# Token-mixing block, product-key expert layer, gated embedding injection, final norm

A Trainium2 kernel in Tile, and a series of changes to it. Each change is traced through the code, then its result is given.

The kernel takes 1,024 tokens in groups of two 128-token tiles: `mix_in` and `mix_out` build the mixed hidden rows, and `choose` and `select` pick 128 experts with softmax gates for each token. Tiles 1 to 4 get a dense gate table in `Wd`, built by one-hot matmuls in the generator `gate_table`, whose pieces `fill()` places between the projections. Tile 0 computes its activated weights early with `u_step` and scatters those into its own table, while tiles 5 to 7 gather expert rows by indirect DMA. `dense()` then streams all experts through TensorE as high and low F32R parts and adds into `accA`; `experts` handles the gathered tiles with VectorE accumulating in PSUM; `back_in` and `back_out` finish every tile. Tile pools with a fixed number of slots for each tag hold the buffers, and the waits derived from reads, writes and slot releases order the engines.

## The inputs

The reference program's inputs, by name, type and shape:

~~~text
x: float32 [1, 1024, 1024]
p: float32 [1, 1, 1024, 256]
g_mix: float32 [1, 1024]
w_in: float32 [1, 1024, 2304]
conv_a_w: float32 [1, 31, 384]
conv_a_b: float32 [1, 384]
ln_a_g: float32 [1, 384]
ln_a_b: float32 [1, 384]
conv_b_w: float32 [1, 3, 256]
ln_c_g: float32 [1, 384]
ln_c_b: float32 [1, 384]
w_s: float32 [1, 6, 128, 128]
b_s: float32 [1, 6, 128]
w_out: float32 [1, 1024, 1024]
g_ffn: float32 [1, 1024]
w_q: float32 [1, 1024, 2048]
sub_keys: float32 [1, 8, 2, 128, 128]
expert_u: float32 [1, 16384, 1024]
expert_v: float32 [1, 16384, 1024]
g_ple: float32 [1, 1024]
w_pe: float32 [1, 256, 1024]
w_pg: float32 [1, 1024, 1024]
g_final: float32 [1024]
~~~

## The kernel

This version passes the check below.

~~~python
from contextlib import ExitStack
import concourse.bass as bass
import concourse.tile as tile
from concourse import mybir
from concourse._compat import with_exitstack
from concourse.masks import make_identity
F32 = mybir.dt.float32
F32R = mybir.dt.float32r
BF = mybir.dt.bfloat16
I32 = mybir.dt.int32
U32 = mybir.dt.uint32
AF = mybir.ActivationFunctionType
OP = mybir.AluOpType
AX = mybir.AxisListType
P = 128
D = 1024
S = 1024
EPS = 1e-6
NEG = -3.4028234663852886e38
NH = 8
K = 16
@with_exitstack
def trunk(ctx: ExitStack, tc: tile.TileContext, x, pT, w_inF, w_inV, chan, ln_c, w_sT, b_s, w_out, g_row,
          w_q, skT, expert_u, expert_uT, expert_v, w_pe, w_pg, out):
    nc = tc.nc
    const = ctx.enter_context(tc.tile_pool(name="const", bufs=1))
    small = ctx.enter_context(tc.tile_pool(name="small", bufs=4))
    pick = ctx.enter_context(tc.tile_pool(name="pick", bufs=3))
    dram = ctx.enter_context(tc.tile_pool(name="dram", bufs=1, space=bass.MemoryType.DRAM))
    def row_const(pool, name, src, i, n):
        t = pool.tile([P, n], F32, name=name)
        nc.sync.dma_start(t, bass.AP(tensor=src.tensor, offset=src.offset + i * n, ap=[[0, P], [1, n]]))
        return t
    ident = const.tile([P, P], F32, name="ident")
    make_identity(nc, ident)
    half = const.tile([P, 8], F32, name="half")
    nc.vector.memset(half, -0.5)
    eps = const.tile([P, 1], F32, name="eps")
    nc.vector.memset(eps, EPS)
    ch = const.tile([P, chan.shape[1]], F32, name="ch")
    nc.sync.dma_start(ch, chan)
    o = 93
    conv_a_b, ln_a_g, ln_a_b = ch[:, o:o + 3], ch[:, o + 3:o + 6], ch[:, o + 6:o + 9]
    conv_b_w = ch[:, o + 9:o + 15]
    g_mix, g_ple = ch[:, o + 15:o + 23], ch[:, o + 23:o + 31]
    g_ffn = row_const(const, "g_ffn", g_row, 0, D)
    rB = const.tile([P, 8], F32, name="rB")
    UAT, GAT, RATE = 6, 6, 3
    FG, BG = 3, 5
    DENSE = (1, 2, 3, 4)
    MIXED = 0
    GATHER = (5, 6, 7)
    UE, WR = 1, 8
    NA = len(DENSE)
    TABLE = DENSE + (MIXED,)
    NT = len(TABLE)
    h1d = [dram.tile([P, D], F32, name=f"h1d{t}") for t in range(8)]
    h2d = {t: dram.tile([P, D], F32, name=f"h2d{t}") for t in GATHER}
    nTd = dram.tile([P, 8, NA * P], F32, name="nTd")
    TG = 32
    Wd = {t: dram.tile([P, P // TG, P, TG], F32, name=f"Wd{t}") for t in TABLE}
    fctx = ExitStack()
    work = fctx.enter_context(tc.tile_pool(name="work", bufs=2))
    gath = fctx.enter_context(tc.tile_pool(name="gathF", bufs=FG))
    group = fctx.enter_context(tc.tile_pool(name="group", bufs=1))
    wstream = fctx.enter_context(tc.tile_pool(name="wstream", bufs=2))
    rowp = fctx.enter_context(tc.tile_pool(name="rowp", bufs=2))
    fconst = fctx.enter_context(tc.tile_pool(name="fconst", bufs=1))
    wbp = fctx.enter_context(tc.tile_pool(name="wbp", bufs=2))
    psum = fctx.enter_context(tc.tile_pool(name="psum", bufs=2, space=bass.MemoryType.PSUM))
    blk = fconst.tile([P, P], F32, name="blk")
    iota = fconst.tile([P, P], F32, name="iota")
    nc.gpsimd.iota(iota, pattern=[[1, P]], base=0, channel_multiplier=0, allow_small_or_imprecise_dtypes=True)
    iotaP = psum.tile([P, P], F32, name="iotaP", bufs=1)
    nc.vector.tensor_copy(iotaP, iota)
    nc.vector.memset(blk, 0.0)
    nc.vector.memset(blk[0:64, 0:64], 1.0 / 64)
    nc.vector.memset(blk[64:128, 64:128], 1.0 / 64)
    HB = 4
    iota16 = fconst.tile([P, K, HB * K], BF, name="iota16")
    nc.gpsimd.iota(iota16, pattern=[[1, K], [0, HB * K]], base=0, channel_multiplier=0,
                   allow_small_or_imprecise_dtypes=True)
    lnc = fconst.tile([P, 2, 384], F32, name="lnc")
    nc.sync.dma_start(lnc, bass.AP(tensor=ln_c.tensor, offset=ln_c.offset, ap=[[0, P], [384, 2], [1, 384]]))
    wsT = fconst.tile([P, 6, P], F32, name="wsT")
    nc.sync.dma_start(wsT, w_sT)
    nc.vector.memset(wsT[64:128, :, 0:64], 0.0)
    bs = fconst.tile([P, 3, P], F32, name="bs")
    for h in range(2):
        nc.sync.dma_start(bs[h * 64:h * 64 + 64],
                          bass.AP(tensor=b_s.tensor, offset=b_s.offset + h * P, ap=[[0, 64], [2 * P, 3], [1, P]]))
    halo_a = fconst.tile([P, 3, 30], F32, name="halo_a")
    nc.vector.memset(halo_a, 0.0)
    halo_b = fconst.tile([P, 2, 2], F32, name="halo_b")
    nc.vector.memset(halo_b, 0.0)
    def rms(h, junk, tag, r=None, eng=nc.vector):
        ss = small.tile([P, 2], F32, name="ss" + tag)
        nc.scalar.activation(junk, h, AF.Square, accum_out=ss[:, 0:1])
        eng.tensor_scalar(ss[:, 1:2], ss[:, 0:1], 1.0 / D, EPS, op0=OP.mult, op1=OP.add)
        if r is None:
            r = small.tile([P, 1], F32, name="r" + tag)
        nc.gpsimd.tensor_tensor(r, ss[:, 1:2], half[:, 0:1], op=OP.pow)
        return r
    def transpose_rows(dst, src, g=None, tag="mm"):
        for c0 in range(0, 8, 4):
            pt = psum.tile([P, 4, P], F32, name=tag)
            for c in range(4):
                nc.tensor.transpose(pt[:, c], src[:, (c0 + c) * P:(c0 + c + 1) * P], ident)
            if g is None:
                nc.scalar.copy(dst[:, c0:c0 + 4], pt)
            else:
                for c in range(4):
                    nc.scalar.activation(dst[:, c0 + c], pt[:, c], AF.Copy, scale=g[:, c0 + c:c0 + c + 1])
    picks, keys, weights = {}, {}, {}
    def mix_in(t0, nt):
        T = nt * P
        aT = group.tile([P, 8, T], F32, name="aT")
        for t in range(nt):
            a = rowp.tile([P, D], F32, name="a")
            nc.sync.dma_start(a, x[(t0 + t) * P:(t0 + t + 1) * P])
            r = rms(a, rowp.tile([P, D], BF, name="junk1", bufs=1), "1")
            nc.scalar.activation(a, a, AF.Copy, scale=r)
            transpose_rows(aT[:, :, t * P:(t + 1) * P], a, g_mix, tag="z")
        yT = group.tile([P, 8, T], F32, name="yT")
        def zchunks(*js):
            pz = psum.tile([P, 2, T], F32, name="z")
            for i, j in enumerate(js):
                w = wstream.tile([P, 8, P], F32, name="w1", bufs=2)
                nc.sync.dma_start(w, w_inF[j])
                for c in range(8):
                    nc.tensor.matmul(pz[:, i], w[:, c], aT[:, c], start=c == 0, stop=c == 7)
            return [pz[:, i] for i in range(len(js))]
        yas, accs = [], []
        for j in range(3):
            pg, pv = zchunks(3 + j, j)
            sg = work.tile([P, T], F32, name="sg")
            nc.scalar.activation(sg, pg, AF.Sigmoid)
            ya = work.tile([P, 30 + T], F32, name="ya", bufs=3)
            nc.scalar.copy(ya[:, 0:30], halo_a[:, j])
            nc.vector.tensor_mul(ya[:, 30:], pv, sg)
            nc.scalar.copy(halo_a[:, j], ya[:, T:T + 30])
            yas.append(ya)
        for j in range(3):
            acc = work.tile([P, T], F32, name="cacc", bufs=3)
            nc.scalar.activation(acc, yas[j][:, 0:T], AF.Identity, scale=ch[:, j * 31:j * 31 + 1],
                                 bias=conv_a_b[:, j:j + 1])
            accs.append(acc)
        for k in range(1, 31):
            for j in range(3):
                nc.vector.scalar_tensor_tensor(accs[j], yas[j][:, k:k + T], ch[:, j * 31 + k:j * 31 + k + 1],
                                               accs[j], op0=OP.mult, op1=OP.add)
        for j in range(2):
            pc, px = zchunks(8 + j, 10 + j)
            cg = work.tile([P, T], F32, name="sg")
            nc.scalar.copy(cg, pc)
            m = work.tile([P, 2 + T], F32, name="mb")
            nc.scalar.copy(m[:, 0:2], halo_b[:, j])
            nc.vector.tensor_mul(m[:, 2:], px, cg)
            nc.scalar.copy(halo_b[:, j], m[:, T:T + 2])
            acc = work.tile([P, T], F32, name="bacc")
            nc.scalar.activation(acc, m[:, 0:T], AF.Copy, scale=conv_b_w[:, j * 3:j * 3 + 1])
            for k in range(1, 3):
                nc.vector.scalar_tensor_tensor(acc, m[:, k:k + T], conv_b_w[:, j * 3 + k:j * 3 + k + 1], acc,
                                               op0=OP.mult, op1=OP.add)
            pb, = zchunks(6 + j)
            nc.vector.tensor_mul(yT[:, 3 + j], pb, acc)
        vn = group.tile([P, nt, 384], F32, name="vn")
        for s in range(3):
            wv = wstream.tile([P, 8, P], F32, name="w1", bufs=2)
            nc.sync.dma_start(wv, w_inV[s])
            for t in range(nt):
                pv = psum.tile([P, 2, 64], F32, name="z")
                for c in range(8):
                    nc.tensor.matmul(pv, aT[:, c, t * P:(t + 1) * P], wv[:, c], start=c == 0, stop=c == 7)
                nc.scalar.copy(vn[:, t, s * P:s * P + P], pv.rearrange("p h c -> p (h c)"))
        for t in range(nt):
            st = small.tile([P, 4, 6], F32, name="st")
            vc = vn[:, t].rearrange("p (h c) -> p h c", h=6)
            nc.vector.tensor_reduce(st[:, 0], vc, axis=AX.X, op=OP.add)
            nc.vector.tensor_scalar(st[:, 1], st[:, 0], 1.0 / 64, None, op0=OP.mult)
            nc.vector.tensor_sub(vc, vc, st[:, 1, :, None].to_broadcast([P, 6, 64]))
            sq = work.tile([P, 6, 64], F32, name="vsq", bufs=1)
            nc.scalar.activation(sq, vc, AF.Square)
            nc.vector.tensor_reduce(st[:, 2], sq, axis=AX.X, op=OP.add)
            nc.vector.tensor_scalar(st[:, 3], st[:, 2], 1.0 / 64, EPS, op0=OP.mult, op1=OP.add)
            rv = small.tile([P, 6], F32, name="rv")
            nc.gpsimd.tensor_tensor(rv, st[:, 3], half[:, 0:6], op=OP.pow)
            nc.vector.tensor_mul(vc, vc, rv[:, :, None].to_broadcast([P, 6, 64]))
            nc.vector.tensor_mul(vn[:, t], vn[:, t], lnc[:, 0])
            nc.vector.tensor_add(vn[:, t], vn[:, t], lnc[:, 1])
        for js in ((0, 1), (2,)):
            for j, pu in zip(js, zchunks(*[12 + j for j in js])):
                u = work.tile([P, nt, P], F32, name="sg")
                nc.scalar.copy(u.rearrange("p a b -> p (a b)"), pu)
                pm = psum.tile([P, nt, P], F32, name="z")
                for t in range(nt):
                    for h in range(2):
                        hh = 2 * j + h
                        nc.tensor.matmul(pm[h * 64:h * 64 + 64, t], vn[:, t, hh * 64:hh * 64 + 64], wsT[:, hh],
                                         start=True, stop=True)
                mx = work.tile([P, nt, P], F32, name="bacc")
                nc.vector.tensor_add(mx, pm, bs[:, j:j + 1].to_broadcast([P, nt, P]))
                nc.vector.tensor_mul(yT[:, 5 + j].rearrange("p (a b) -> p a b", a=nt), mx, u)
        for j in range(3):
            acc = accs[j]
            pm = psum.tile([P, 2, T], F32, name="z")
            nc.tensor.matmul(pm[:, 0], blk, acc, start=True, stop=True)
            xc = work.tile([P, T], F32, name="xc")
            nc.vector.tensor_sub(xc, acc, pm[:, 0])
            sq = work.tile([P, T], F32, name="csq")
            nc.scalar.activation(sq, xc, AF.Square)
            nc.tensor.matmul(pm[:, 1], blk, sq, start=True, stop=True)
            rs = work.tile([P, T], F32, name="csq")
            nc.scalar.activation(rs, pm[:, 1], AF.Sqrt, bias=eps)
            nc.vector.reciprocal(rs, rs)
            nc.vector.tensor_mul(xc, xc, rs)
            nc.scalar.activation(yT[:, j], xc, AF.Silu, bias=ln_a_b[:, j:j + 1], scale=ln_a_g[:, j:j + 1])
        return yT
    def mix_out(t0, nt, yT):
        T = nt * P
        nT = group.tile([P, 8, T], F32, name="nT")
        hs = rowp.tile([P, nt, D], F32, name="h", bufs=1)
        nc.sync.dma_start(hs, x[t0 * P:(t0 + nt) * P].rearrange("(t p) d -> p t d", p=P))
        for s in range(8):
            w = wstream.tile([P, 8, P], F32, name="wo", bufs=2)
            nc.sync.dma_start(w, w_out[s])
            po = psum.tile([P, nt, P], F32, name="mm")
            for t in range(nt):
                for c in range(8):
                    nc.tensor.matmul(po[:, t], yT[:, c, t * P:(t + 1) * P], w[:, c], start=c == 0, stop=c == 7)
            h = hs[:, :, s * P:s * P + P]
            nc.vector.tensor_add(h, po, h)
            fill()
        for t in range(nt):
            h = hs[:, t]
            nc.sync.dma_start(h1d[t0 + t], h)
            r = rms(h, rowp.tile([P, D], BF, name="junk2", bufs=1), "2", rB[:, t0 + t:t0 + t + 1])
            nc.vector.scalar_tensor_tensor(h, h, r, g_ffn, op0=OP.mult, op1=OP.mult)
            transpose_rows(nT[:, :, t * P:(t + 1) * P], h)
        own = [t for t in range(nt) if t0 + t in DENSE]
        if own:
            a0 = DENSE.index(t0 + own[0]) * P
            nc.sync.dma_start(nTd[:, :, a0:a0 + len(own) * P], nT[:, :, own[0] * P:(own[-1] + 1) * P])
        return nT
    def choose(t0, nt, nT):
        T = nt * P
        top = []
        for t in range(nt):
            tv = work.tile([P, 2, NH, K], F32, name="tv")
            ti = work.tile([P, 2, NH, K], U32, name="ti")
            top.append((tv, ti))
        for h in range(NH):
            pq = psum.tile([P, 2, T], F32, name="mm")
            sk = wstream.tile([P, 2, P], F32, name="sk", bufs=2)
            nc.sync.dma_start(sk, skT[:, 2 * h:2 * h + 2])
            for side in range(2):
                w = wstream.tile([P, 8, P], F32, name="w3", bufs=2)
                nc.sync.dma_start(w, w_q[2 * h + side])
                for c in range(8):
                    nc.tensor.matmul(pq[:, side], w[:, c], nT[:, c], start=c == 0, stop=c == 7)
            q = work.tile([P, 2, T], F32, name="q", bufs=1)
            nc.scalar.copy(q, pq)
            ps = psum.tile([P, nt, 2, P], F32, name="mm")
            s = work.tile([P, nt, 2, P], F32, name="s")
            for t in range(nt):
                for side in range(2):
                    nc.tensor.matmul(ps[:, t, side], q[:, side, t * P:(t + 1) * P], sk[:, side],
                                     start=True, stop=True)
            nc.scalar.copy(s, ps)
            for t in range(nt):
                tv, ti = top[t]
                for side in range(2):
                    top16(tv[:, side, h], ti[:, side, h], s[:, t, side])
            fill()
        for t in range(nt):
            picks[t0 + t] = select(t0 + t, *top[t])
    filler, n_gt = [], [0]
    def fill():
        for _ in range(RATE):
            while filler:
                if next(filler[0], None) is None:
                    filler.pop(0)
                    continue
                break
    def top16(v, i, s):
        nc.vector.max(v[:, 0:8], s)
        nc.vector.max_index(i[:, 0:8], v[:, 0:8], s)
        s2 = work.tile([P, s.shape[1]], F32, name="s2", bufs=4)
        nc.vector.match_replace(s2, v[:, 0:8], s, NEG)
        nc.vector.max(v[:, 8:16], s2)
        nc.vector.max_index(i[:, 8:16], v[:, 8:16], s2)
    def select(t, tv, ti):
        cand = work.tile([P, NH, 80], F32, name="cand", bufs=1)
        v1, v2 = tv[:, 0], tv[:, 1]
        nc.vector.tensor_add(cand[:, :, 0:16], v1[:, :, 0:1].to_broadcast([P, NH, 16]), v2)
        nc.vector.tensor_add(cand[:, :, 16:72].rearrange("p h (i j) -> p h i j", i=7),
                             v1[:, :, 1:8, None].to_broadcast([P, NH, 7, 8]),
                             v2[:, :, None, 0:8].to_broadcast([P, NH, 7, 8]))
        nc.vector.tensor_add(cand[:, :, 72:80], v1[:, :, 8:16], v2[:, :, 0:1].to_broadcast([P, NH, 8]))
        vals = work.tile([P, NH, K], F32, name="vals")
        pos = work.tile([P, NH, K], U32, name="pos")
        for h in range(NH):
            top16(vals[:, h], pos[:, h], cand[:, h])
        f = work.tile([P, 5, NH * K], BF, name="pf")
        p_ = pos.rearrange("p h k -> p (h k)")
        sh = work.tile([P, NH * K], U32, name="sh")
        nc.vector.tensor_scalar(sh, p_, 3, None, op0=OP.logical_shift_right)
        nc.vector.tensor_copy(f[:, 0], p_)
        nc.vector.tensor_scalar(f[:, 1], sh, -1.0, 0.0, op0=OP.add, op1=OP.max)
        nc.vector.scalar_tensor_tensor(f[:, 1], f[:, 0], -64.0, f[:, 1], op0=OP.add, op1=OP.max)
        ib = work.tile([P, 2, NH * K], BF, name="ib")
        nc.vector.tensor_copy(ib[:, 0], f[:, 1])
        nc.vector.tensor_scalar(f[:, 2], f[:, 1], 8.0, 8.0, op0=OP.mult, op1=OP.add)
        nc.vector.scalar_tensor_tensor(f[:, 2], f[:, 1], 64.0, f[:, 2], op0=OP.add, op1=OP.min)
        nc.vector.tensor_scalar(f[:, 3], f[:, 1], 0.0, 8.0, op0=OP.is_equal, op1=OP.mult)
        nc.vector.tensor_sub(f[:, 4], f[:, 0], f[:, 2])
        nc.vector.tensor_add(ib[:, 1], f[:, 4], f[:, 3])
        own = work if t in GATHER else wbp
        e = own.tile([P, 2, NH * K], F32, name="e", bufs=2 if t in GATHER else 5)
        for side in range(2):
            for h0 in range(0, NH, HB):
                c = slice(h0 * K, (h0 + HB) * K)
                tb = work.tile([P, K, HB, K], BF, name="tb", bufs=1)
                nc.scalar.copy(tb, ti[:, side, h0:h0 + HB].rearrange("p h i -> p i h")[:, :, :, None]
                               .to_broadcast([P, K, HB, K]))
                oh = work.tile([P, K, HB * K], BF, name="oh", bufs=2)
                nc.vector.tensor_tensor(oh, iota16, ib[:, side, None, c].to_broadcast([P, K, HB * K]), op=OP.is_equal)
                nc.vector.tensor_tensor(oh, oh, tb.rearrange("p i h k -> p i (h k)"), op=OP.mult)
                for w in (8, 4, 2):
                    nc.vector.tensor_add(oh[:, 0:w], oh[:, 0:w], oh[:, w:2 * w])
                nc.vector.tensor_add(e[:, side, c], oh[:, 0], oh[:, 1])
        own = wbp if t in DENSE else pick
        gate = own.tile([P, NH, K], F32, name="gate", bufs=4 if t in DENSE else 3)
        nc.vector.tensor_sub(gate, vals, vals[:, :, 0:1].to_broadcast([P, NH, K]))
        nc.scalar.activation(gate, gate, AF.Exp)
        gs = small.tile([P, 2, NH], F32, name="gs")
        nc.vector.tensor_reduce(gs[:, 0], gate, axis=AX.X, op=OP.add)
        nc.vector.reciprocal(gs[:, 1], gs[:, 0])
        nc.vector.tensor_mul(gate, gate, gs[:, 1, :, None].to_broadcast([P, NH, K]))
        gate = gate.rearrange("p h k -> p (h k)")
        keys[t] = e
        if t in DENSE:
            return None, gate
        idx = pick.tile([P, NH * K], I32, name="idx")
        nc.vector.scalar_tensor_tensor(idx, e[:, 0], 128.0, e[:, 1], op0=OP.mult, op1=OP.add)
        return idx, gate
    def gate_table(t):
        e, gate = keys[t], weights.get(t, picks[t][1])
        gT = wbp.tile([P, P], F32, name="gT", bufs=1)
        eT = wbp.tile([P, 2, P], F32, name="eT", bufs=1)
        pe = psum.tile([P, 4, P], F32, name="gt", bufs=3)
        nc.tensor.transpose(pe[:, 0], gate, ident)
        for side in range(2):
            nc.tensor.transpose(pe[:, 1 + side], e[:, side], ident)
        nc.scalar.copy(gT, pe[:, 0])
        mT = wbp.tile([P, P], F32, name="mT", bufs=1)
        nc.scalar.activation(mT, pe[:, 0], AF.Copy, scale=-1.0)
        nc.scalar.copy(eT, pe[:, 1:3])
        for g in range(P // TG):
            st = wbp.tile([P, P, TG], F32, name="st")
            for q in range(0, TG, 4):
                c = g * TG + q
                n_gt[0] += 1
                oh1 = wbp.tile([P, 4, P], F32, name="oh1", bufs=2)
                nc.vector.tensor_tensor(oh1, iotaP[:, None, :].to_broadcast([P, 4, P]),
                                        eT[:, 0, c:c + 4, None].to_broadcast([P, 4, P]), op=OP.is_equal)
                oh2 = wbp.tile([P, 4, P], F32, name="oh2", bufs=2)
                for k in range(4):
                    k2, gk = eT[:, 1, c + k:c + k + 1], gT[:, c + k:c + k + 1]
                    if n_gt[0] % 2:
                        nc.gpsimd.tensor_scalar(oh2[:, k], iota, k2, gk, op0=OP.is_equal, op1=OP.mult)
                    elif t == MIXED:
                        nc.vector.tensor_scalar(oh2[:, k], iotaP, k2, gk, op0=OP.is_equal, op1=OP.mult)
                    else:
                        nc.scalar.activation(oh2[:, k], iota, AF.Square, scale=-1.0, bias=k2)
                        nc.scalar.activation(oh2[:, k], oh2[:, k], AF.Relu, bias=gk, scale=mT[:, c + k:c + k + 1])
                pw = psum.tile([P, P, 4], F32, name="gt", bufs=3)
                for k in range(4):
                    nc.tensor.matmul(pw[:, :, k], oh2[:, k], oh1[:, k], start=True, stop=True)
                nc.scalar.copy(st[:, :, q:q + 4], pw)
                if q % 8:
                    yield True
            nc.sync.dma_start(Wd[t][:, g], st)
    def dense():
        T = NA * P
        NG = 4
        nT = []
        nh = dhold.tile([P, 8, T], F32R, name="nh", bufs=1)
        nl = dhold.tile([P, 8, T], F32R, name="nl", bufs=1)
        for c in range(8):
            raw = da.tile([P, T], F32, name="ah" if c % 2 else "al")
            nc.sync.dma_start(raw, nTd[:, c])
            nc.scalar.copy(nh[:, c], raw)
            nc.vector.tensor_sub(nl[:, c], raw, nh[:, c].bitcast(F32))
        vraw, a_s, ws, ms = {}, {}, {}, {}
        def u_stage(b):
            if b % NG == 0:
                w = dw.tile([P, T // TG, NG, TG], F32, name="w")
                for i, t in enumerate(DENSE):
                    nc.sync.dma_start(w[:, i * (P // TG):(i + 1) * (P // TG)], Wd[t][:, :, b:b + NG])
                ws[b // NG] = w
                wm = dm.tile([P, P // TG, NG, TG], F32, name="wm")
                nc.sync.dma_start(wm, Wd[MIXED][:, :, b:b + NG])
                wm = wm.rearrange("p g n t -> p n g t")
                mh = dm.tile([P, NG, P], F32R, name="mh")
                mh_ = mh.rearrange("p n (g t) -> p n g t", t=TG)
                nc.scalar.copy(mh_, wm)
                ml = dm.tile([P, NG, P], F32R, name="ml")
                nc.gpsimd.tensor_tensor(ml.rearrange("p n (g t) -> p n g t", t=TG), wm, mh_.bitcast(F32),
                                        op=OP.subtract)
                ms[b // NG] = mh, ml
            u = du.tile([P, 8, P], F32, name="u")
            nc.sync.dma_start(u, expert_uT[b])
            uh = du.tile([P, 8, P], F32R, name="uh")
            nc.scalar.copy(uh, u)
            ul = du.tile([P, 8, P], F32R, name="ul")
            nc.gpsimd.tensor_tensor(ul, u, uh.bitcast(F32), op=OP.subtract)
            v = dv.tile([P, D], F32, name="v")
            nc.sync.dma_start(v, expert_v[b * P:(b + 1) * P])
            for s in range(2):
                vh = dv.tile([P, 512], F32R, name="vh", bufs=NG * 2 + 1)
                nc.scalar.copy(vh, v[:, s * 512:s * 512 + 512])
                vl = dv.tile([P, 512], F32R, name="vl", bufs=NG * 2 + 1)
                nc.gpsimd.tensor_tensor(vl, v[:, s * 512:s * 512 + 512], vh.bitcast(F32), op=OP.subtract)
                vraw[b, s] = vh, vl
            ph = psum.tile([P, T], F32, name="z")
            for c in range(8):
                nc.tensor.matmul(ph, uh[:, c], nh[:, c], start=c == 0, stop=False)
                nc.tensor.matmul(ph, uh[:, c], nl[:, c], start=False, stop=False)
                nc.tensor.matmul(ph, ul[:, c], nh[:, c], start=False, stop=c == 7)
            nc.scalar.activation(ph, ph, AF.Gelu_apprx_tanh)
            wv = ws[b // NG][:, :, b % NG]
            nc.vector.tensor_mul(ph.rearrange("p (g t) -> p g t", t=TG), ph.rearrange("p (g t) -> p g t", t=TG), wv)
            ah = da.tile([P, T], F32R, name="ah")
            nc.scalar.copy(ah, ph)
            al = da.tile([P, T], F32R, name="al")
            nc.vector.tensor_sub(al, ph, ah.bitcast(F32))
            a_s[b] = ah, al
        def v_stage(g):
            order = [(s, t) for s in range(2) for t in range(NT)]
            if g == P // NG - 1:
                order.sort(key=lambda st: st[1])
            for s, t in order:
                po = psum.tile([P, 512], F32, name="mm")
                for i in range(NG):
                    b = g * NG + i
                    ah, al = a_s[b] if t < NA else [m[:, i] for m in ms[g]]
                    vh, vl = vraw[b, s]
                    c = slice(t * P, (t + 1) * P) if t < NA else slice(0, P)
                    nc.tensor.matmul(po, ah[:, c], vh, start=i == 0, stop=False)
                    nc.tensor.matmul(po, ah[:, c], vl, start=False, stop=False)
                    nc.tensor.matmul(po, al[:, c], vh, start=False, stop=i == NG - 1)
                o_ = accA[:, t, s * 512:s * 512 + 512]
                nc.vector.tensor_add(o_, po, o_)
        NB = P
        for b in range(NG):
            u_stage(b)
        for g in range(NB // NG):
            if g + 1 < NB // NG:
                u_stage(NG * (g + 1))
            v_stage(g)
            if g + 1 < NB // NG:
                for i in range(1, NG):
                    u_stage(NG * (g + 1) + i)
    KB = 32
    acts, ns = {}, {}
    def u_step(t, b, front=False):
        idx, gate = picks[t]
        if (t, front) not in ns:
            h = gath.tile([P, D], F32, name="hrow", bufs=1)
            nc.sync.dma_start(h, h1d[t])
            n = h if front else psumG.tile([P, D], F32, name="nP")
            nc.scalar.activation(n, h, AF.Copy, scale=rB[:, t:t + 1])
            nc.vector.tensor_mul(n, n, g_ffn)
            ns[t, front] = n
        dots = small.tile([P, KB], F32, name="dots", bufs=2)
        for k in range(b * KB, (b + 1) * KB):
            ug = gath.tile([P, D], F32, name="g")
            nc.gpsimd.indirect_dma_start(out=ug, out_offset=None, in_=expert_u,
                                         in_offset=bass.IndirectOffsetOnAxis(ap=idx[:, k:k + 1], axis=0))
            nc.vector.scalar_tensor_tensor(ug, ug, 1.0, ns[t, front], op0=OP.mult, op1=OP.mult,
                                           accum_out=dots[:, k - b * KB:k - b * KB + 1])
        if t == MIXED:
            if b == 0:
                weights[t] = pick.tile([P, P], F32, name="wm", bufs=1)
            act = weights[t][:, b * KB:(b + 1) * KB]
        else:
            act = small.tile([P, KB], F32, name="act", bufs=4)
        nc.scalar.activation(act, dots, AF.Gelu_apprx_tanh)
        nc.gpsimd.tensor_tensor(act, act, gate[:, b * KB:(b + 1) * KB], op=OP.mult)
        acts[t, b] = act
    def experts(tiles):
        steps = [(t, b) for t in tiles for b in range(P // KB)]
        accs = {}
        def v_step(t, b):
            idx, gate = picks[t]
            if b == 0:
                h = gath.tile([P, D], F32, name="hrow", bufs=1)
                nc.sync.dma_start(h, h1d[t])
                acc = psumG.tile([P, D], F32, name="accP")
                nc.scalar.copy(acc, h)
                accs[t] = acc
            acc, act = accs[t], acts.pop((t, b))
            for k in range(KB):
                vg = gath.tile([P, D], F32, name="g")
                kk = b * KB + k
                nc.gpsimd.indirect_dma_start(out=vg, out_offset=None, in_=expert_v,
                                             in_offset=bass.IndirectOffsetOnAxis(ap=idx[:, kk:kk + 1], axis=0))
                nc.vector.scalar_tensor_tensor(acc, vg, act[:, k:k + 1], acc, op0=OP.mult, op1=OP.add)
            if b == P // KB - 1:
                h = gath.tile([P, D], F32, name="hrow", bufs=1)
                nc.scalar.copy(h, acc)
                if t == GATHER[-1]:
                    return h
                nc.sync.dma_start(h2d[t], h)
        prev = None
        for st in steps:
            if st not in acts:
                u_step(*st)
            if prev is not None:
                v_step(*prev)
            prev = st
        return v_step(*prev)
    def back_in(t, h):
        a = rows.tile([P, D], F32, name="a")
        r = rms(h, a, "1", eng=nc.gpsimd)
        nc.scalar.activation(a, h, AF.Copy, scale=r)
        hi = rows.tile([P, 8, P], F32R, name="nTh")
        lo = rows.tile([P, 8, P], F32R, name="nTl")
        for c0 in range(0, 8, 4):
            pt = psum.tile([P, 4, P], F32, name="z")
            for c in range(4):
                nc.tensor.transpose(pt[:, c], a[:, (c0 + c) * P:(c0 + c + 1) * P], ident)
            nc.scalar.copy(hi[:, c0:c0 + 4], pt)
            nc.vector.tensor_sub(lo[:, c0:c0 + 4], pt, hi[:, c0:c0 + 4].bitcast(F32))
        return hi, lo
    def back_out(t, h, nT):
        pr = bk.tile([P, 2, P], F32, name="pT")
        nc.sync.dma_start(pr, pT[:, :, t * P:(t + 1) * P])
        ph = bk.tile([P, 2, P], F32R, name="pTh")
        nc.scalar.copy(ph, pr)
        pl = bk.tile([P, 2, P], F32R, name="pTl")
        nc.gpsimd.tensor_tensor(pl, pr, ph.bitcast(F32), op=OP.subtract)
        def product(s, a, w):
            po = psum.tile([P, 512], F32, name="mm")
            n = len(w[0])
            for c in range(n):
                for i, (x_, y_) in enumerate(((0, 0), (1, 0), (0, 1))):
                    nc.tensor.matmul(po, a[x_][:, c], w[s][c][y_], start=c == i == 0, stop=c == n - 1 and i == 2)
            return po
        for s in range(2):
            pg = product(s, nT, wpg)
            sg = bk.tile([P, 512], F32, name="sg")
            nc.scalar.activation(sg, pg, AF.Sigmoid)
            pe = product(s, (ph, pl), wpe)
            nc.vector.tensor_mul(sg, pe, sg)
            hs = h[:, s * 512:s * 512 + 512]
            nc.vector.tensor_add(hs, hs, sg)
        o_ = bk.tile([P, D], F32, name="o", bufs=1)
        r = rms(h, o_, "2", eng=nc.gpsimd)
        nc.vector.scalar_tensor_tensor(o_, h, r, g_final, op0=OP.mult, op1=OP.mult)
        nc.sync.dma_start(out[t * P:(t + 1) * P], o_)
    for t0, nt in ((0, 2), (2, 2), (4, 2), (6, 2)):
        yT = mix_in(t0, nt)
        choose(t0, nt, mix_out(t0, nt, yT))
        if t0 == UAT:
            for b in range(P // KB):
                u_step(MIXED, b, True)
        filler.extend(gate_table(t0 + t) for t in range(nt) if t0 + t in DENSE)
        if t0 == GAT:
            filler.append(gate_table(MIXED))
    while filler:
        fill()
    for b in range(UE):
        u_step(GATHER[0], b, True)
    fctx.close()
    psumG = ctx.enter_context(tc.tile_pool(name="psumG", bufs=1, space=bass.MemoryType.PSUM, reuse_waits="tile"))
    psum = ctx.enter_context(tc.tile_pool(name="psum2", bufs=2, space=bass.MemoryType.PSUM, reuse_waits="tile"))
    hold = ctx.enter_context(tc.tile_pool(name="hold", bufs=1, reuse_waits="tile"))
    gath = ctx.enter_context(tc.tile_pool(name="gath", bufs=BG, reuse_waits="tile"))
    accA = hold.tile([P, NT, D], F32, name="accA")
    for i, t in enumerate(TABLE):
        nc.sync.dma_start(accA[:, i], h1d[t])
    dctx = ExitStack()
    dhold = dctx.enter_context(tc.tile_pool(name="dhold", bufs=1, reuse_waits="tile"))
    du = dctx.enter_context(tc.tile_pool(name="du", bufs=2, reuse_waits="tile"))
    dw = dctx.enter_context(tc.tile_pool(name="dw", bufs=2, reuse_waits="tile"))
    da = dctx.enter_context(tc.tile_pool(name="da", bufs=5, reuse_waits="tile"))
    dv = dctx.enter_context(tc.tile_pool(name="dv", bufs=2, reuse_waits="tile"))
    dm = dctx.enter_context(tc.tile_pool(name="dm", bufs=2, reuse_waits="tile"))
    dense()
    dctx.close()
    h_last = experts(GATHER)
    rows = ctx.enter_context(tc.tile_pool(name="rows", bufs=2, reuse_waits="tile"))
    wraw = ctx.enter_context(tc.tile_pool(name="wraw", bufs=WR, reuse_waits="tile"))
    wfirst = ctx.enter_context(tc.tile_pool(name="wfirst", bufs=1, reuse_waits="tile"))
    bk = ctx.enter_context(tc.tile_pool(name="bk", bufs=2, reuse_waits="tile"))
    def back_weight(pool, name, src, g=None):
        raw = wraw.tile([P, 512], F32, name="wr")
        nc.sync.dma_start(raw, src)
        hi = pool.tile([P, 512], F32R, name=name + "h", bufs=1)
        lo = pool.tile([P, 512], F32R, name=name + "l", bufs=1)
        if g is not None:
            nc.scalar.activation(raw, raw, AF.Copy, scale=g)
        nc.scalar.copy(hi, raw)
        nc.gpsimd.tensor_tensor(lo, raw, hi.bitcast(F32), op=OP.subtract)
        return hi, lo
    wpg = [[back_weight((wfirst, bk)[s], f"wpg{s}{c}", w_pg[s, :, c], g_ple[:, c:c + 1]) for c in range(8)] for s in range(2)]
    wpe = [[back_weight(bk, f"wpe{s}{c}", w_pe[:, c, s * 512:s * 512 + 512]) for c in range(2)] for s in range(2)]
    g_final = row_const(bk, "g_final", g_row, 1, D)
    prev = None
    for t in TABLE + GATHER:
        if t in TABLE:
            h = accA[:, TABLE.index(t)]
        elif t == GATHER[-1]:
            h = h_last
        else:
            h = bk.tile([P, D], F32, name="hb")
            nc.sync.dma_start(h, h2d[t])
        nT = back_in(t, h)
        if prev:
            back_out(*prev)
        prev = t, h, nT
    back_out(*prev)
def kernel(x, p, g_mix, w_in, conv_a_w, conv_a_b, ln_a_g, ln_a_b, conv_b_w, ln_c_g, ln_c_b, w_s, b_s, w_out,
           g_ffn, w_q, sub_keys, expert_u, expert_v, g_ple, w_pe, w_pg, g_final):
    import numpy as np
    import concourse.bacc as bacc
    from concourse.bass_utils import run_bass_kernel_spmd
    def col(a, n):
        a = a.reshape(-1, n, P)
        return a.transpose(2, 1, 0).reshape(P, -1)
    wi = w_in[0].reshape(8, P, 2304)
    arrays = {
        "x": x[0],
        "pT": p[0, 0].T.reshape(2, P, S).transpose(1, 0, 2),
        "w_inF": wi[:, :, :1920].reshape(8, P, 15, P).transpose(2, 1, 0, 3),
        "w_inV": wi[:, :, 1920:].reshape(8, P, 3, P).transpose(2, 1, 0, 3),
        "chan": np.concatenate([col(conv_a_w[0], 3), col(conv_a_b[0], 3), col(ln_a_g[0], 3), col(ln_a_b[0], 3),
                                col(conv_b_w[0], 2), col(g_mix[0], 8), col(g_ple[0], 8)], axis=1),
        "ln_c": np.stack([ln_c_g[0], ln_c_b[0]]),
        "w_sT": w_s[0].transpose(2, 0, 1),
        "b_s": b_s[0],
        "w_out": w_out[0].reshape(8, P, 8, P).transpose(2, 1, 0, 3),
        "g_row": np.stack([g_ffn[0], g_final]),
        "w_q": w_q[0].reshape(8, P, 16, P).transpose(2, 1, 0, 3),
        "skT": sub_keys[0].transpose(3, 0, 1, 2).reshape(P, 16, P),
        "expert_u": expert_u[0],
        "expert_uT": expert_u[0].reshape(P, P, 8, P).transpose(0, 3, 2, 1),
        "expert_v": expert_v[0],
        "w_pe": w_pe[0].reshape(2, P, D).transpose(1, 0, 2),
        "w_pg": w_pg[0].reshape(8, P, 2, 512).transpose(2, 1, 0, 3),
    }
    arrays = {k: np.ascontiguousarray(v) for k, v in arrays.items()}
    nc = bacc.Bacc("TRN2", target_bir_lowering=False, num_devices=1)
    args = [nc.dram_tensor(k, a.shape, mybir.dt.from_np(a.dtype), kind="ExternalInput").ap()
            for k, a in arrays.items()]
    out = nc.dram_tensor("out", (S, D), F32, kind="ExternalOutput").ap()
    with tile.TileContext(nc, schedule_with_timeline_sim=True) as tc:
        trunk(tc, *args, out)
    r = run_bass_kernel_spmd(nc, [arrays], core_ids=[0])
    return r.results[0]["out"].reshape(1, S, D)
~~~

## The check

Each version is built for the chip and then run in the instruction-level simulator with its race detector on. The run must end, and the outputs must be finite and agree with the reference within bounds. A version can fail by a data race (a PSUM bank conflict among them), a semaphore race, a deadlock, NaN or inf, wrong values, a read of memory that it has not written, or a refusal by the build. The simulator fills memory that was never written with NaN and refuses most reads of bytes that still belong to an earlier tile. Tile gives a tile its slot at its first write; tiles of one tag take their slots in the order in which the code first writes them, while other ready work may be reordered; a deadlock over slots is found when the kernel is built.

## Change 1, to the kernel above

~~~diff
--- before.py
+++ after.py
@@ -330,7 +330,7 @@
                     nc.vector.tensor_add(oh[:, 0:w], oh[:, 0:w], oh[:, w:2 * w])
                 nc.vector.tensor_add(e[:, side, c], oh[:, 0], oh[:, 1])
         own = wbp if t in DENSE else pick
-        gate = own.tile([P, NH, K], F32, name="gate", bufs=4 if t in DENSE else 3)
+        gate = own.tile([P, NH, K], F32, name="gate", bufs=4)
         nc.vector.tensor_sub(gate, vals, vals[:, :, 0:1].to_broadcast([P, NH, K]))
         nc.scalar.activation(gate, gate, AF.Exp)
         gs = small.tile([P, 2, NH], F32, name="gs")
@@ -345,7 +345,7 @@
         nc.vector.scalar_tensor_tensor(idx, e[:, 0], 128.0, e[:, 1], op0=OP.mult, op1=OP.add)
         return idx, gate
     def gate_table(t):
-        e, gate = keys[t], weights.get(t, picks[t][1])
+        e, gate = keys[t], picks[t][1]
         gT = wbp.tile([P, P], F32, name="gT", bufs=1)
         eT = wbp.tile([P, 2, P], F32, name="eT", bufs=1)
         pe = psum.tile([P, 4, P], F32, name="gt", bufs=3)
~~~

This change makes `gate_table` take `picks[t][1]` for every tile instead of looking in `weights` first, and gives tag `gate` four slots in either pool. Two things are to be checked: whether the `gate` transposed into `gT` for `MIXED` is the factor that `v_stage` must multiply with `expert_v`, and whether the `gate` tiles in `pick` stay intact in four slots until their last read.

Four calls `u_step(MIXED, b, True)` fill `weights[0]` with `Gelu_apprx_tanh` of tile 0's 128 dots, times `gate`. `gate_table(MIXED)` takes `picks[0][1]`, the bare softmax, and transposes that into `gT`; from there it goes through `oh2`, `pw` and `st` into `Wd[0]`.

In `dense()`, tiles 1 to 4 multiply their table by the activated `ph` in `u_stage`. Tile 0 takes the branch `[m[:, i] for m in ms[g]]`, the high and low parts of `Wd[0]`, and these go straight into the matmuls with `vh` and `vl`. Its factor on `expert_v` is the gate alone, where the gate times the activated dot product is due.

In `pick`, tag `gate` is written for tiles 0, 5, 6 and 7: four tiles in four slots, so each keeps its bytes to its last read. In `wbp`, tiles 1 to 4 likewise fill four. The data arrives intact, but it is the wrong factor: `accA[:, 4]` adds an unactivated expert sum, and rows 0 to 127 of `out` are wrong.

Verdict: it gives wrong values.

Result: the version gave wrong values.

~~~text
output 0 (1, 1024, 1024): relative error 8.906e-02 (under 2e-2 is asked for); farthest at (0, 31, 895): -0.9145848751068115 for 1.179900050163269
~~~

## Change 2, to the kernel above

~~~diff
--- before.py
+++ after.py
@@ -25,10 +25,10 @@
     nc = tc.nc
     const = ctx.enter_context(tc.tile_pool(name="const", bufs=1))
     small = ctx.enter_context(tc.tile_pool(name="small", bufs=4))
-    pick = ctx.enter_context(tc.tile_pool(name="pick", bufs=3))
+    pick = ctx.enter_context(tc.tile_pool(name="pick", bufs=4))
     dram = ctx.enter_context(tc.tile_pool(name="dram", bufs=1, space=bass.MemoryType.DRAM))
     def row_const(pool, name, src, i, n):
-        t = pool.tile([P, n], F32, name=name)
+        t = pool.tile([P, n], F32, name=name, bufs=1)
         nc.sync.dma_start(t, bass.AP(tensor=src.tensor, offset=src.offset + i * n, ap=[[0, P], [1, n]]))
         return t
     ident = const.tile([P, P], F32, name="ident")
@@ -45,14 +45,14 @@
     g_mix, g_ple = ch[:, o + 15:o + 23], ch[:, o + 23:o + 31]
     g_ffn = row_const(const, "g_ffn", g_row, 0, D)
     rB = const.tile([P, 8], F32, name="rB")
-    UAT, GAT, RATE = 6, 6, 3
-    FG, BG = 3, 5
+    UAT, RATE = 6, 3
+    FG, BG = 3, 7
     DENSE = (1, 2, 3, 4)
-    MIXED = 0
-    GATHER = (5, 6, 7)
+    EARLY = 0
+    GATHER = (0, 5, 6, 7)
     UE, WR = 1, 8
     NA = len(DENSE)
-    TABLE = DENSE + (MIXED,)
+    TABLE = DENSE
     NT = len(TABLE)
     h1d = [dram.tile([P, D], F32, name=f"h1d{t}") for t in range(8)]
     h2d = {t: dram.tile([P, D], F32, name=f"h2d{t}") for t in GATHER}
@@ -330,7 +330,7 @@
                     nc.vector.tensor_add(oh[:, 0:w], oh[:, 0:w], oh[:, w:2 * w])
                 nc.vector.tensor_add(e[:, side, c], oh[:, 0], oh[:, 1])
         own = wbp if t in DENSE else pick
-        gate = own.tile([P, NH, K], F32, name="gate", bufs=4 if t in DENSE else 3)
+        gate = own.tile([P, NH, K], F32, name="gate", bufs=4)
         nc.vector.tensor_sub(gate, vals, vals[:, :, 0:1].to_broadcast([P, NH, K]))
         nc.scalar.activation(gate, gate, AF.Exp)
         gs = small.tile([P, 2, NH], F32, name="gs")
@@ -345,7 +345,7 @@
         nc.vector.scalar_tensor_tensor(idx, e[:, 0], 128.0, e[:, 1], op0=OP.mult, op1=OP.add)
         return idx, gate
     def gate_table(t):
-        e, gate = keys[t], weights.get(t, picks[t][1])
+        e, gate = keys[t], picks[t][1]
         gT = wbp.tile([P, P], F32, name="gT", bufs=1)
         eT = wbp.tile([P, 2, P], F32, name="eT", bufs=1)
         pe = psum.tile([P, 4, P], F32, name="gt", bufs=3)
@@ -369,8 +369,6 @@
                     k2, gk = eT[:, 1, c + k:c + k + 1], gT[:, c + k:c + k + 1]
                     if n_gt[0] % 2:
                         nc.gpsimd.tensor_scalar(oh2[:, k], iota, k2, gk, op0=OP.is_equal, op1=OP.mult)
-                    elif t == MIXED:
-                        nc.vector.tensor_scalar(oh2[:, k], iotaP, k2, gk, op0=OP.is_equal, op1=OP.mult)
                     else:
                         nc.scalar.activation(oh2[:, k], iota, AF.Square, scale=-1.0, bias=k2)
                         nc.scalar.activation(oh2[:, k], oh2[:, k], AF.Relu, bias=gk, scale=mT[:, c + k:c + k + 1])
@@ -392,23 +390,13 @@
             nc.sync.dma_start(raw, nTd[:, c])
             nc.scalar.copy(nh[:, c], raw)
             nc.vector.tensor_sub(nl[:, c], raw, nh[:, c].bitcast(F32))
-        vraw, a_s, ws, ms = {}, {}, {}, {}
+        vraw, a_s, ws = {}, {}, {}
         def u_stage(b):
             if b % NG == 0:
                 w = dw.tile([P, T // TG, NG, TG], F32, name="w")
                 for i, t in enumerate(DENSE):
                     nc.sync.dma_start(w[:, i * (P // TG):(i + 1) * (P // TG)], Wd[t][:, :, b:b + NG])
                 ws[b // NG] = w
-                wm = dm.tile([P, P // TG, NG, TG], F32, name="wm")
-                nc.sync.dma_start(wm, Wd[MIXED][:, :, b:b + NG])
-                wm = wm.rearrange("p g n t -> p n g t")
-                mh = dm.tile([P, NG, P], F32R, name="mh")
-                mh_ = mh.rearrange("p n (g t) -> p n g t", t=TG)
-                nc.scalar.copy(mh_, wm)
-                ml = dm.tile([P, NG, P], F32R, name="ml")
-                nc.gpsimd.tensor_tensor(ml.rearrange("p n (g t) -> p n g t", t=TG), wm, mh_.bitcast(F32),
-                                        op=OP.subtract)
-                ms[b // NG] = mh, ml
             u = du.tile([P, 8, P], F32, name="u")
             nc.sync.dma_start(u, expert_uT[b])
             uh = du.tile([P, 8, P], F32R, name="uh")
@@ -444,9 +432,9 @@
                 po = psum.tile([P, 512], F32, name="mm")
                 for i in range(NG):
                     b = g * NG + i
-                    ah, al = a_s[b] if t < NA else [m[:, i] for m in ms[g]]
+                    ah, al = a_s[b]
                     vh, vl = vraw[b, s]
-                    c = slice(t * P, (t + 1) * P) if t < NA else slice(0, P)
+                    c = slice(t * P, (t + 1) * P)
                     nc.tensor.matmul(po, ah[:, c], vh, start=i == 0, stop=False)
                     nc.tensor.matmul(po, ah[:, c], vl, start=False, stop=False)
                     nc.tensor.matmul(po, al[:, c], vh, start=False, stop=i == NG - 1)
@@ -480,7 +468,7 @@
                                          in_offset=bass.IndirectOffsetOnAxis(ap=idx[:, k:k + 1], axis=0))
             nc.vector.scalar_tensor_tensor(ug, ug, 1.0, ns[t, front], op0=OP.mult, op1=OP.mult,
                                            accum_out=dots[:, k - b * KB:k - b * KB + 1])
-        if t == MIXED:
+        if t == EARLY:
             if b == 0:
                 weights[t] = pick.tile([P, P], F32, name="wm", bufs=1)
             act = weights[t][:, b * KB:(b + 1) * KB]
@@ -565,14 +553,12 @@
         choose(t0, nt, mix_out(t0, nt, yT))
         if t0 == UAT:
             for b in range(P // KB):
-                u_step(MIXED, b, True)
+                u_step(EARLY, b, True)
         filler.extend(gate_table(t0 + t) for t in range(nt) if t0 + t in DENSE)
-        if t0 == GAT:
-            filler.append(gate_table(MIXED))
     while filler:
         fill()
     for b in range(UE):
-        u_step(GATHER[0], b, True)
+        u_step(GATHER[1], b, True)
     fctx.close()
     psumG = ctx.enter_context(tc.tile_pool(name="psumG", bufs=1, space=bass.MemoryType.PSUM, reuse_waits="tile"))
     psum = ctx.enter_context(tc.tile_pool(name="psum2", bufs=2, space=bass.MemoryType.PSUM, reuse_waits="tile"))
@@ -587,7 +573,6 @@
     dw = dctx.enter_context(tc.tile_pool(name="dw", bufs=2, reuse_waits="tile"))
     da = dctx.enter_context(tc.tile_pool(name="da", bufs=5, reuse_waits="tile"))
     dv = dctx.enter_context(tc.tile_pool(name="dv", bufs=2, reuse_waits="tile"))
-    dm = dctx.enter_context(tc.tile_pool(name="dm", bufs=2, reuse_waits="tile"))
     dense()
     dctx.close()
     h_last = experts(GATHER)
~~~

This change drops the table path for tile 0, gathers that tile in `experts` with its `u_step` still run early, and resizes `pick`, `gath` and the row constants. Two things are to be checked: whether the early `acts` of tiles 0 and 5, with their `idx`, keep their slots until `v_step` reads them, and whether the pools open together fit in SBUF with `BG` at 7.

`acts[0, b]` are slices of `weights[0]`, the only tile of tag `wm` in `pick`; `acts[5, 0]` sits in one of four `act` slots of `small`. Both pools stay open to the end. `experts` finds these five keys and skips their `u_step`. The next `act` written is (5, 1), while only (5, 0) is unread, so two slots are live. Tags `idx` and `gate` in `pick` serve tiles 0, 5, 6 and 7 with four slots each, and none is handed on.

The Trainium skill, under "SBUF — State Buffer", leaves 224 − 16, about 208 KiB per partition. In the front phase only `pick` grows, by two 512-byte slots, and the open pools total about 212,400.

With `BG` at 7, `gath` takes 8 × 4,096 = 32,768 and `accA` 16,384. The dense pools add 139,264, and with `const`, `small` and `pick` that phase needs about 200,300. At the end `rows`, `wraw`, `wfirst` and `bk` take 24,576, 16,384, 32,768 and 75,776, about 210,500 in all. Every phase fits.

Verdict: it passes the check.

Result: the version passed the check.

## Change 3, to the kernel above

~~~diff
--- before.py
+++ after.py
@@ -60,18 +60,19 @@
     TG = 32
     Wd = {t: dram.tile([P, P // TG, P, TG], F32, name=f"Wd{t}") for t in TABLE}
     fctx = ExitStack()
-    work = fctx.enter_context(tc.tile_pool(name="work", bufs=2))
-    gath = fctx.enter_context(tc.tile_pool(name="gathF", bufs=FG))
     group = fctx.enter_context(tc.tile_pool(name="group", bufs=1))
     wstream = fctx.enter_context(tc.tile_pool(name="wstream", bufs=2))
     rowp = fctx.enter_context(tc.tile_pool(name="rowp", bufs=2))
+    gath = fctx.enter_context(tc.tile_pool(name="gathF", bufs=FG))
+    work = fctx.enter_context(tc.tile_pool(name="work", bufs=2))
     fconst = fctx.enter_context(tc.tile_pool(name="fconst", bufs=1))
-    wbp = fctx.enter_context(tc.tile_pool(name="wbp", bufs=2))
+    wbp = fctx.enter_context(tc.tile_pool(name="wbp", bufs=2, side="right"))
     psum = fctx.enter_context(tc.tile_pool(name="psum", bufs=2, space=bass.MemoryType.PSUM))
+    psumT = fctx.enter_context(tc.tile_pool(name="psumT", bufs=3, space=bass.MemoryType.PSUM))
     blk = fconst.tile([P, P], F32, name="blk")
     iota = fconst.tile([P, P], F32, name="iota")
     nc.gpsimd.iota(iota, pattern=[[1, P]], base=0, channel_multiplier=0, allow_small_or_imprecise_dtypes=True)
-    iotaP = psum.tile([P, P], F32, name="iotaP", bufs=1)
+    iotaP = psumT.tile([P, P], F32, name="iotaP", bufs=1)
     nc.vector.tensor_copy(iotaP, iota)
     nc.vector.memset(blk, 0.0)
     nc.vector.memset(blk[0:64, 0:64], 1.0 / 64)
@@ -374,7 +375,7 @@
                     else:
                         nc.scalar.activation(oh2[:, k], iota, AF.Square, scale=-1.0, bias=k2)
                         nc.scalar.activation(oh2[:, k], oh2[:, k], AF.Relu, bias=gk, scale=mT[:, c + k:c + k + 1])
-                pw = psum.tile([P, P, 4], F32, name="gt", bufs=3)
+                pw = psumT.tile([P, P, 4], F32, name="gt")
                 for k in range(4):
                     nc.tensor.matmul(pw[:, :, k], oh2[:, k], oh1[:, k], start=True, stop=True)
                 nc.scalar.copy(st[:, :, q:q + 4], pw)
@@ -399,16 +400,6 @@
                 for i, t in enumerate(DENSE):
                     nc.sync.dma_start(w[:, i * (P // TG):(i + 1) * (P // TG)], Wd[t][:, :, b:b + NG])
                 ws[b // NG] = w
-                wm = dm.tile([P, P // TG, NG, TG], F32, name="wm")
-                nc.sync.dma_start(wm, Wd[MIXED][:, :, b:b + NG])
-                wm = wm.rearrange("p g n t -> p n g t")
-                mh = dm.tile([P, NG, P], F32R, name="mh")
-                mh_ = mh.rearrange("p n (g t) -> p n g t", t=TG)
-                nc.scalar.copy(mh_, wm)
-                ml = dm.tile([P, NG, P], F32R, name="ml")
-                nc.gpsimd.tensor_tensor(ml.rearrange("p n (g t) -> p n g t", t=TG), wm, mh_.bitcast(F32),
-                                        op=OP.subtract)
-                ms[b // NG] = mh, ml
             u = du.tile([P, 8, P], F32, name="u")
             nc.sync.dma_start(u, expert_uT[b])
             uh = du.tile([P, 8, P], F32R, name="uh")
@@ -437,6 +428,20 @@
             nc.vector.tensor_sub(al, ph, ah.bitcast(F32))
             a_s[b] = ah, al
         def v_stage(g):
+            b = g * NG
+            if g == 0:
+                for i, t in enumerate(TABLE):
+                    nc.sync.dma_start(accA[:, i], h1d[t])
+            wm = dm.tile([P, P // TG, NG, TG], F32, name="wm")
+            nc.sync.dma_start(wm, Wd[MIXED][:, :, b:b + NG])
+            wm = wm.rearrange("p g n t -> p n g t")
+            mh = dm.tile([P, NG, P], F32R, name="mh")
+            mh_ = mh.rearrange("p n (g t) -> p n g t", t=TG)
+            nc.scalar.copy(mh_, wm)
+            ml = dm.tile([P, NG, P], F32R, name="ml")
+            nc.gpsimd.tensor_tensor(ml.rearrange("p n (g t) -> p n g t", t=TG), wm, mh_.bitcast(F32),
+                                    op=OP.subtract)
+            ms[b // NG] = mh, ml
             order = [(s, t) for s in range(2) for t in range(NT)]
             if g == P // NG - 1:
                 order.sort(key=lambda st: st[1])
@@ -560,34 +565,40 @@
         r = rms(h, o_, "2", eng=nc.gpsimd)
         nc.vector.scalar_tensor_tensor(o_, h, r, g_final, op0=OP.mult, op1=OP.mult)
         nc.sync.dma_start(out[t * P:(t + 1) * P], o_)
-    for t0, nt in ((0, 2), (2, 2), (4, 2), (6, 2)):
-        yT = mix_in(t0, nt)
-        choose(t0, nt, mix_out(t0, nt, yT))
+    def finish(t0, nt, nT):
+        choose(t0, nt, nT)
         if t0 == UAT:
             for b in range(P // KB):
                 u_step(MIXED, b, True)
         filler.extend(gate_table(t0 + t) for t in range(nt) if t0 + t in DENSE)
         if t0 == GAT:
             filler.append(gate_table(MIXED))
+    waits = []
+    for t0, nt in ((0, 2), (2, 2), (4, 2), (6, 2)):
+        yT = mix_in(t0, nt)
+        while waits:
+            finish(*waits.pop())
+        waits.append((t0, nt, mix_out(t0, nt, yT)))
+        if t0 < 0:
+            finish(*waits.pop())
+    finish(*waits.pop())
     while filler:
         fill()
     for b in range(UE):
         u_step(GATHER[0], b, True)
     fctx.close()
+    psum = ctx.enter_context(tc.tile_pool(name="psum2", bufs=2, space=bass.MemoryType.PSUM, reuse_waits="tile"))
     psumG = ctx.enter_context(tc.tile_pool(name="psumG", bufs=1, space=bass.MemoryType.PSUM, reuse_waits="tile"))
-    psum = ctx.enter_context(tc.tile_pool(name="psum2", bufs=2, space=bass.MemoryType.PSUM, reuse_waits="tile"))
-    hold = ctx.enter_context(tc.tile_pool(name="hold", bufs=1, reuse_waits="tile"))
+    hold = ctx.enter_context(tc.tile_pool(name="hold", bufs=1, side="right", reuse_waits="tile"))
     gath = ctx.enter_context(tc.tile_pool(name="gath", bufs=BG, reuse_waits="tile"))
     accA = hold.tile([P, NT, D], F32, name="accA")
-    for i, t in enumerate(TABLE):
-        nc.sync.dma_start(accA[:, i], h1d[t])
     dctx = ExitStack()
     dhold = dctx.enter_context(tc.tile_pool(name="dhold", bufs=1, reuse_waits="tile"))
     du = dctx.enter_context(tc.tile_pool(name="du", bufs=2, reuse_waits="tile"))
     dw = dctx.enter_context(tc.tile_pool(name="dw", bufs=2, reuse_waits="tile"))
     da = dctx.enter_context(tc.tile_pool(name="da", bufs=5, reuse_waits="tile"))
     dv = dctx.enter_context(tc.tile_pool(name="dv", bufs=2, reuse_waits="tile"))
-    dm = dctx.enter_context(tc.tile_pool(name="dm", bufs=2, reuse_waits="tile"))
+    dm = dctx.enter_context(tc.tile_pool(name="dm", bufs=2, side="right", reuse_waits="tile"))
     dense()
     dctx.close()
     h_last = experts(GATHER)
~~~

This change defers each group's `choose` past the next `mix_in`, adds pool `psumT`, reorders and re-sides pools, and moves the `accA` and `wm` loads into `v_stage`. Two things are to be checked: whether the tags of `psum` and `psumT`, including the one holding `pe`, fit together in the PSUM banks, and whether `nT` keeps its slot until the deferred `choose` has read it.

The pool `psum` serves tags `z` and `mm` with two slots each. It also still serves `pe = psum.tile([P, 4, P], F32, name="gt", bufs=3)`, because of tag `gt` only `pw` moved to the new pool. The largest tile of each of these tags is 2 KiB per partition, one bank, so `psum` needs 2 + 2 + 3 = 7 banks. `psumT` holds `iotaP` in one slot, padded to a bank, and its own tag `gt` in three, so it needs 4 banks.

The Trainium skill, under "PSUM — Partial Sum Buffer", gives 8 banks per partition. The two pools are open together until `fctx.close()` and ask for 11. `psum` is opened first and takes 7, so `psumT` finds one bank where it needs four.

`nT` has one slot in `group`. `finish(*waits.pop())` stands after the next `mix_in` and before the next `mix_out`, so `choose` reads the old `nT` ahead of the line that writes the new one, and this place holds. The bank count decides: `psumT` cannot be placed when the kernel is built.

Verdict: the build refuses it.

Result: the version was refused by the build.

~~~text
ValueError: Not enough space for pool "psumT" with 8 kb per partition, max_allocated=0 in MemoryType.PSUM. There was 1 banks left
  Pool allocated at kernel.py:71
  line 671, in kernel: trunk(tc, *args, out)
~~~

## Change 4, to the kernel above

~~~diff
--- before.py
+++ after.py
@@ -234,7 +234,7 @@
         for t in range(nt):
             h = hs[:, t]
             nc.sync.dma_start(h1d[t0 + t], h)
-            r = rms(h, rowp.tile([P, D], BF, name="junk2", bufs=1), "2", rB[:, t0 + t:t0 + t + 1])
+            r = rms(h, rowp.tile([P, D], BF, name="junk1", bufs=1), "2", rB[:, t0 + t:t0 + t + 1])
             nc.vector.scalar_tensor_tensor(h, h, r, g_ffn, op0=OP.mult, op1=OP.mult)
             transpose_rows(nT[:, :, t * P:(t + 1) * P], h)
         own = [t for t in range(nt) if t0 + t in DENSE]
@@ -251,7 +251,7 @@
             top.append((tv, ti))
         for h in range(NH):
             pq = psum.tile([P, 2, T], F32, name="mm")
-            sk = wstream.tile([P, 2, P], F32, name="sk", bufs=2)
+            sk = wstream.tile([P, 2, P], F32, name="sk", bufs=1)
             nc.sync.dma_start(sk, skT[:, 2 * h:2 * h + 2])
             for side in range(2):
                 w = wstream.tile([P, 8, P], F32, name="w3", bufs=2)
@@ -285,7 +285,7 @@
     def top16(v, i, s):
         nc.vector.max(v[:, 0:8], s)
         nc.vector.max_index(i[:, 0:8], v[:, 0:8], s)
-        s2 = work.tile([P, s.shape[1]], F32, name="s2", bufs=4)
+        s2 = work.tile([P, s.shape[1]], F32, name="s2", bufs=2)
         nc.vector.match_replace(s2, v[:, 0:8], s, NEG)
         nc.vector.max(v[:, 8:16], s2)
         nc.vector.max_index(i[:, 8:16], v[:, 8:16], s2)
~~~

This change lets `mix_out` use tag `junk1` in place of `junk2`, and reduces `sk` to one slot and `s2` to two. Two things are to be checked: whether each `s2` is fully read by `max` and `max_index` before its slot is written again, and whether one slot each for `sk` and `junk1` can be handed on without a cycle of waits.

In `top16`, `nc.vector.match_replace` writes `s2`, and the `nc.vector.max` and `nc.vector.max_index` below it are its only readers, all on VectorE. With two slots, the third `s2` takes its slot after the first one's `max_index`, which stands two `top16` calls earlier in the code. The release covers both readers, so no value is overwritten unread.

`sk` for one head is read by the four matmuls into `ps`, two tiles by two sides. Those need `q`, which needs `pq` and the two `w3` loads of the same head. All of these stand before the next head's `nc.sync.dma_start(sk, ...)`, so that DMA waits only for earlier work, and nothing the matmuls need lies behind it.

`junk1` is only the full-size output of the `AF.Square` activation in `rms`. The sum that is used leaves through `accum_out` into `ss`. Each `junk1` tile has that single access on ScalarE, in `mix_in` and `mix_out` alike, so its slot passes from one finished activation to the next with no circle.

Verdict: it passes the check.

Result: the version passed the check.
